# A change to a kernel

A Trainium2 kernel in raw Bass. Each change is traced through the code before it is run; then its result is given, and at the end why.

## The inputs

From the reference program:

~~~python
D_MODEL = 1024
BATCH = 1
SEQ = 1024
DEPTH = 2
N_META = 16
HEAD_DIM = 64
N_HEADS = D_MODEL // HEAD_DIM
N_A_LAYERS = DEPTH // 2
N_B_LAYERS = DEPTH - N_A_LAYERS
DECAY_LORA = 64
ICLR_LORA = 64
VRES_LORA = 32
Q_BLOCK = 128
NORM_EPS = 1e-6
GN_EPS = 64e-5
A_IN_WIDTH = 4 * D_MODEL + DECAY_LORA + ICLR_LORA
kernel_name = "yoco_rwkv7_fox_hybrid"
_drawn_inputs = setup_inputs
def setup_inputs(seed: int = 0) -> dict:
    key = jax.random.key(seed)
    ks = iter(jax.random.split(key, 40))
    D, H, NA, NB = D_MODEL, N_HEADS, N_A_LAYERS, N_B_LAYERS
    def nrm(shape, scale):
        return scale * jax.random.normal(next(ks), shape, jnp.float32)
    def unif(shape):
        return jax.random.uniform(next(ks), shape, jnp.float32, 0.05, 0.95)
    return {
        "x": nrm((BATCH, SEQ, D), 1.0),
        "meta_tokens": nrm((N_META, D), 1.0),
        "a_norm": 1.0 + nrm((NA, D), 0.1),
        "a_w_in": nrm((NA, D, A_IN_WIDTH), D ** -0.5),
        "a_shift_mu": unif((NA, A_IN_WIDTH)),
        "a_vres_down": nrm((NA - 1, D, VRES_LORA), D ** -0.5),
        "a_vres_mu": unif((NA - 1, VRES_LORA)),
        "a_vres_up": nrm((NA - 1, VRES_LORA, D), VRES_LORA ** -0.5),
        "a_vres_bias": 0.5 + nrm((NA - 1, D), 0.1),
        "a_decay_up": nrm((NA, DECAY_LORA, D), 0.5 * DECAY_LORA ** -0.5),
        "a_decay_bias": -0.5 + nrm((NA, D), 0.5),
        "a_iclr_up": nrm((NA, ICLR_LORA, D), ICLR_LORA ** -0.5),
        "a_iclr_bias": nrm((NA, D), 0.1),
        "a_k_k": 0.85 + nrm((NA, D), 0.05),
        "a_k_a": 1.0 + nrm((NA, D), 0.05),
        "a_r_k": nrm((NA, D), 0.1),
        "a_gn_w": 1.0 + nrm((NA, D), 0.1),
        "a_gn_b": nrm((NA, D), 0.02),
        "a_w_out": nrm((NA, D, D), 0.5 * D ** -0.5),
        "kv_norm": 1.0 + nrm((D,), 0.1),
        "kv_w": nrm((D, 2 * D + H), D ** -0.5),
        "kv_f_bias": 3.0 + nrm((H,), 0.5),
        "k_norm": 1.0 + nrm((HEAD_DIM,), 0.1),
        "b_norm": 1.0 + nrm((NB, D), 0.1),
        "b_w_in": nrm((NB, D, 2 * D), D ** -0.5),
        "b_q_norm": 1.0 + nrm((NB, HEAD_DIM), 0.1),
        "b_w_out": nrm((NB, D, D), 0.5 * D ** -0.5),
    }
def setup_inputs(seed=0):
    import zlib
    import numpy as np
    out = dict(_drawn_inputs(seed))
    spreads = {}
    factors = {'meta_tokens': 3.75,
     'a_decay_up': 3.6,
     'a_iclr_bias': 5.31,
     'a_k_k': 8.0,
     'a_k_a': 4.152,
     'a_gn_b': 8.0,
     'kv_norm': 4.775,
     'kv_f_bias': 2.835,
     'k_norm': 8.0,
     'b_norm': 4.862,
     'b_q_norm': 7.581}
    for name, (base, spread) in spreads.items():
        noise = np.random.default_rng([zlib.crc32(name.encode()), seed]).standard_normal(out[name].shape)
        drawn = base * np.exp(spread * noise) if base else spread * noise
        out[name] = __import__('jax').numpy.asarray(drawn.astype(out[name].dtype))
    for name, factor in factors.items():
        out[name] = (out[name] * factor).astype(out[name].dtype)
    return out
~~~

## The kernel

This version passes the check below. Parts that the changes do not touch are left out, as marked.

~~~python
from contextlib import ExitStack
import numpy as np
import concourse.bass as bass
from concourse import mybir
F32 = mybir.dt.float32
F32R = mybir.dt.float32r
BF16 = mybir.dt.bfloat16
ALU = mybir.AluOpType
ACT = mybir.ActivationFunctionType
AX = mybir.AxisListType
P = 128
D = 1024
SEQ = 1024
META = 16
T = SEQ + META
HD = 64
H = D // HD
KO = D // P
SEG = 348
TP = 3 * SEG
# ... lines 21 to 32 left out
SCALE = HD ** -0.5
# ... lines 34 to 49 left out
        self.w_loaded0 = sem("w_loaded0")
        self.w_loaded1 = sem("w_loaded1")
        self.w_scaled = sem("w_scaled")
        self.w_hi = sem("w_hi")
        self.w_half = sem("w_half")
        self.w_lo = sem("w_lo")
        self.proj_done = sem("proj_done")
# ... lines 57 to 67 left out
        self.h_ln = sem("h_ln")
# ... lines 69 to 71 left out
        self.x_lo = sem("x_lo")
# ... lines 73 to 128 left out
        self.rp_ready = sem("rp_ready")
        self.y0_ready = sem("y0_ready")
# ... lines 131 to 152 left out
        self.f_logit = sem("f_logit")
        self.f_abs = sem("f_abs")
        self.f_ln = sem("f_ln")
        self.f_min = sem("f_min")
        self.f_log = sem("f_log")
        self.f_cum = sem("f_cum")
        self.c_scaled = sem("c_scaled")
        self.c_hi = sem("c_hi")
        self.c_lo = sem("c_lo")
        self.c_stored = sem("c_stored")
        self.h_stored = sem("h_stored")
        self.setup_b = sem("setup_b")
        self.setup_bp = sem("setup_bp")
        self.b_done = sem("b_done")
# ... lines 167 to 199 left out
def build(nc, x, meta, rows, w_in, up, w_out, kv_w, f_bias, b_w_in, b_w_out, ident_d, masks_d, levels_d,
          causal_d, out):
    ctx = ExitStack()
    with ctx:
        def sb(name, shape, dt=F32):
            return ctx.enter_context(nc.sbuf_tensor(name, shape, dt))
        S = Signals(lambda name: ctx.enter_context(nc.semaphore(name)))
# ... lines 207 to 230 left out
        EPS_RMS, EPS_GN, LN_BACK = (cst[:, i:i + 1] for i in range(3))
        xh = sb("xh", [P, KO, TP], F32R)
        xl = sb("xl", [P, KO, TP], F32R)
        wr = sb("wr", [P, 2, KO, P])
        wh = sb("wh", [P, 4, KO, P], F32R)
        wl = sb("wl", [P, 4, KO, P], F32R)
# ... lines 237 to 248 left out
        chi, clo = (a[:, 2:4, :, :].rearrange("p s k c -> p (s k c)")[:, 0:TP] for a in (wh, wl))
        ps = ctx.enter_context(nc.psum_tensor("ps", [P, 8, 512], F32))
        at = [0]
# ... lines 252 to 259 left out
        h_t = carve(KO * TP).rearrange("p (k t) -> p k t", k=KO)
# ... lines 261 to 265 left out
        at[0] = 0
        SEG_T = [(0, META + 2 * P)] + [(META + i * P, META + (i + 2) * P) for i in (2, 4, 6)]
        NSEG, SW = len(SEG_T), META + 2 * P
# ... lines 269 to 288 left out
        at[0] = tiles_at
        mut_lo = carve(TP + 1)
        at[0] = front_at
        osq = [carve(TP), carve(TP)]
        at[0] = 0
        kb, qb, zb, vb, bsq, brs, zg = (carve_b(TP) for _ in range(7))
# ... lines 295 to 299 left out
        at[0] = 6 * TP
        f_in = carve_b(TP)
        at[0] += 2 * NT * P
        f_a, f_b = carve_b(TP), carve_b(TP)
        at[0] = 0
        obq = [carve_b(SEQ), carve_b(SEQ)]
        fin = [carve_b(SEQ), carve_b(SEQ)]
# ... lines 307 to 312 stand in the diff
            return params[:, c:c + n]
        def q(i):
            return pp[:, i:i + 1]
        def f32(a):
            return a.bitcast(F32)
        TILE_TOK = [META] + [P] * KO
        TILE_AT = [0] + [META + P * i for i in range(KO)]
        N_A = 1
        N_AO = N_A + 4 * KO
        N_F = N_AO + KO
        N_B = N_F + 1
# ... lines 324 to 336 left out
        L_VROW1, L_K, L_SK, L_Q, L_SQ, L_V, L_VROW0, L_Z = 0, 2, 5, 8, 11, 14, 17, 19
        NCH = 22
        B_G, B_SM, B_ST, B_PV = (0, 1), (2, 3), (4, 5), (6, 7)
# ... lines 340 to 342 left out
        def proj(j, i, *between):
            return [("proj", j, i, 0), *between, ("proj", j, i, 1)]
        def order(e, more):
# ... lines 346 to 380 left out
            steps = [("scores", e, 0)]
            for g in range(len(GROUPS)):
                steps += fill[g]
                if g + 1 < len(GROUPS):
                    steps += [("scores", e, g + 1)]
                steps += [("weighted", e, g)]
            return steps
# ... lines 388 to 394 stand in the diff
                    + [("smax", 0, i) for i in range(5)] + of(3)
                    + [("smax", 0, i) for i in range(5, NS)] + [("maxrow", 0)])
        LEVELS = 6
        B_SY, B_P, B_R, B_M, B_GA = 0, 1, (2, 3), (4, 5), (6, 7)
        S_COLS, Y_AT, META_AT = slice(0, CH), 4 * CH, 6 * CH
        HALVES = (slice(0, CH), slice(CH, P))
        A_BA, A_BR, A_KA, A_KR = (slice(i * CH, (i + 1) * CH) for i in range(4))
# ... lines 402 to 431 left out
        def round_order(s_, early, late, chain, front, weights, store=True):
            steps = [("amat", (0,)), ("tr", (0,))] if early and s_ == 0 else []
            for i in range(8):
                both = ((EARLY[i] if early else []), (LATE[i] if late else []))
                for half in both if i % 2 else both[::-1]:
                    steps += half
                if early and i == 0:
                    steps += [("amat", (1, 2))]
                if front and i == 0:
                    steps += [("low",)]
                if chain:
                    steps += CHAIN[i]
                if early and i == 0:
                    steps += [("tr", (1, 2))]
                if chain and i == 4:
                    steps += [("gn1",)]
                fill = list(FRONT_IN[i]) if front else []
                if i == 5:
                    gn2 = ([("gn2",)] if chain else []) + ([("rsqrt",)] if front or chain else [])
                    fill = gn2[:1] + fill[:1] + gn2[1:] + fill[1:] if chain else fill[:1] + gn2 + fill[1:]
                steps += fill
                if store and i == 2:
                    steps += [("gn3",)]
                if late and i == 7:
                    steps += [("chain", 0)]
                if weights and s_ == 2:
                    steps += {2: [("split", 0, 0)], 3: [("split", 0, 1)], 4: [("split", 1, 0)],
                              6: [("split", 1, 1)], 7: [("upf",)]}.get(i, [])
                if weights and s_ == 3:
                    steps += {0: [("split", 2, 0)], 1: [("split", 2, 1)], 3: [("split", 3, 0)],
                              4: [("split", 3, 1)]}.get(i, [])
            return steps
        def last_round_order():
            steps, row = [], 0
            for st_ in round_order(NSEG - 1, True, True, True, False, False):
                steps.append(st_)
                if st_[0] in ("x", "wu"):
# ... lines 469 to 474 stand in the diff
            sync = sp_
            for dst, src in ((ident[:, :], ident_d), (masks[:, :], masks_d), (levels[:, :], levels_d),
                             (causal_f, causal_d), (fb_in[0:H, :], f_bias)):
                sync.dma_start(dst, src).then_inc(S.consts_loaded, 16)
            sync.dma_start(prow[0:NROWS, :], rows).then_inc(S.rows_loaded, 16)
# ... lines 480 to 484 left out
            def load_w(n, src, slot, wait):
                if wait is not None:
                    sync.wait_ge(S.w_lo, wait)
                    if not isinstance(wait, int):
                        sync.sem_inc(S.w_asked, 1)
                sync.dma_start(wr[:, slot, :, 0:src.shape[2]], src).then_inc(W_LOADED[slot], 16)
# ... lines 491 to 498 left out
            wo = w_out.rearrange("(k p) n -> p k n", p=P)
            for n in (N_AO, N_AO + 1):
                load_w(n, wo[:, :, (n - N_AO) * P:(n - N_AO + 1) * P], n % 2, n)
            sync.wait_ge(S.z_gate, NSEG * KO)
            sync.wait_ge(S.b_tilde, NSEG * KO)
            for k in range(KO):
                sync.wait_ge(S.out_free, NSEG * (k + 2))
# ... lines 506 to 516 stand in the diff
                cols = [sync.snap(p * P + base) for base in (0, D)]
                for j, (w, col) in enumerate(((kvw, cols[0]), (bw, cols[0]), (kvw, cols[1]), (bw, cols[1]))):
                    load_w(None, w[:, :, bass.ds(col, P)], (N_B + j) % 2, 4 * p + N_B + j)
            bwo = b_w_out.rearrange("(k p) n -> p k n", p=P)
            for k in range(2):
                load_w(N_BO + k, bwo[:, :, k * P:(k + 1) * P], (N_BO + k) % 2, N_BO + k)
            sync.wait_ge(S.stacked, 10 * KO)
            for k in range(KO):
                sync.wait_ge(S.ob_free, 2 * k + 3)
                if k >= 2:
                    sync.wait_ge(S.x_lo, 3 * KO + k - 1)
# ... lines 528 to 546 left out
        def _(pool):
# ... lines 548 to 556 left out
            pool.dma_start(xt_scr, h_t.rearrange("p k t -> p (k t)")).then_inc(S.xt_stored, 16)
            def scale_w(slot, gain, loaded, width=P):
                pool.wait_ge(W_LOADED[slot], loaded)
                pool.tensor_tensor(wr[:, slot, :, 0:width], wr[:, slot, :, 0:width],
                                   param(gain, KO).unsqueeze(2).to_broadcast([P, KO, width]),
                                   ALU.mult).then_inc(S.w_scaled, 1)
            def round_pool(p, s_, steps):
                F, n3 = NSEG * p + s_ + 1, NSEG * p + s_ - 3
                s1 = (s_ + 1) % NSEG
                t0, t1 = SEG_T[s1]
                n = t1 - t0
                dst = slice(3 * P - n, 3 * P)
                for st_ in steps:
                    kind = st_[0]
                    if kind in ("k", "v", "r", "z") and st_[1] < 2:
                        continue
                    if kind == "decay":
                        pool.wait_ge(S.cumlog, F + 1)
                        pool.tensor_tensor(lw[:, 0:n], cum[:, 0:n], lw[:, 0:n], ALU.subtract).then_inc(S.cum_before, 1)
                    elif kind == "kraw":
                        pool.wait_ge(S.k_mix, F + 1)
                        pool.wait_ge(S.shifted, 4 * F + 2)
                        pool.wait_ge(S.kk_raw, F + 1)
                        pool.tensor_tensor(kr[:, 0:n], kr[:, 0:n], mix[:, 0:n], ALU.mult).then_inc(S.k_new, 1)
                        pool.wait_ge(S.exp_neg, F + 1)
                        pool.wait_ge(S.k_new, F + 1)
                        if not (isinstance(F, int) and F == 0):
                            pool.wait_ge(S.tr_done, tiles_before(p + (s1 == 0), s1))
                        pool.tensor_tensor(k_t[:, dst], kr[:, 0:n], cum[:, 0:n], ALU.mult).then_inc(S.k_tilde, 1)
                    elif kind == "anorm":
                        pool.wait_ge(S.kk_norm, F + 1)
                        pool.wait_ge(S.kk_sumsq, F + 1)
                        pool.tensor_tensor(sq[:, 0:n], kk[:, 0:n], aa[:, 0:n], ALU.mult).then_inc(S.kk_a, 1)
                        pool.wait_ge(S.kk_a, F + 1)
                        pool.tensor_tensor(b_t[:, dst], sq[:, 0:n], cum[:, 0:n], ALU.mult).then_inc(S.b_tilde, 1)
                    elif kind == "gn3":
                        pair, sg = unit_back(p, s_, 3)
                        g0, g1 = SEG_T[sg]
                        if n3:
                            pool.wait_ge(S.out_stored, 16 * n3)
                            pool.sem_inc(S.out_free, 1)
                        pool.wait_ge(S.out_ready, n3 + 1 + NSEG)
                        pool.dma_start(oa_scr[pair][:, g0:g1], y_t[:, g0:g1]).then_inc(S.out_stored, 16)
            pool.wait_ge(S.xt_stored, 16)
            pool.wait_ge(S.x_lo, KO)
            pool.wait_ge(S.shifted, 1)
            pool.sem_inc(S.out_free, NSEG)
# ... lines 604 to 607 left out
            for p in range(KO - 2):
                round_pool(p, 3, round_order(3, True, True, True, True, True))
                for s_ in range(3):
                    round_pool(p + 1, s_, round_order(s_, True, True, True, True, s_ == 2))
            round_pool(KO - 2, 3, round_order(3, True, True, True, True, True))
            for s_ in range(3):
# ... lines 614 to 620 stand in the diff
            scale_w(N_F % 2, C_KVN, 16 * (N_F // 2 + 1), H)
            pool.wait_ge(S.res_added, KO)
            pool.dma_start(xt_scr, h_t.rearrange("p k t -> p (k t)")).then_inc(S.h_stored, 16)
            def scale_b(q_, j):
# ... lines 625 to 637 stand in the diff
            pool.wait_ge(S.setup_bp, 6)
            for e in range(2):
                pool.memset(f32(qc2[e][HD:HD + 1, :]), 0.0).then_inc(S.setup_bp, 1)
            pool.wait_ge(S.setup_bp, 8)
            pool.wait_ge(S.c_stored, 32)
            pool.sem_inc(S.ob_free, 1)
            def store_ob(p, e):
                pool.wait_ge(S.o_gated, 2 * p + e + 2)
# ... lines 646 to 653 stand in the diff
                scale_b(p + 1, 2)
                if p:
                    store_ob(p - 1, 1)
                scale_b(p + 1, 3)
                store_ob(p, 0)
# ... lines 659 to 661 left out
            pool.wait_ge(S.w_scaled, 1 + 4 * KO)
            pool.sem_inc(S.w_scaled, 1)
# ... lines 664 to 667 left out
        def _(act):
            def split_hi(slot, loaded, scaled, hi_free, width=P, slot_hi=None):
                if scaled is None:
                    act.wait_ge(W_LOADED[slot], loaded)
                else:
                    act.wait_ge(S.w_scaled, scaled)
                if hi_free is not None:
                    act.wait_ge(S.proj_done, hi_free + AFTER_A)
                act.activation(wh[:, slot if slot_hi is None else slot_hi, :, 0:width], wr[:, slot, :, 0:width], ACT.Copy).then_inc(S.w_hi, 1)
            def normalise(r):
                if r == 0:
                    for k in range(KO):
# ... lines 680 to 683 left out
                        act.activation(sq2[k % 2], h_t[:, k, :], ACT.Square).then_inc(S.h_sq, 1)
# ... lines 685 to 687 left out
                act.activation(seg3(rstd), G[0], ACT.Ln, scale=1.0 / D, bias=EPS_RMS).then_inc(S.h_ln, 1)
                act.wait_ge(S.h_ln, r + 1)
                act.activation(rstd, rstd, ACT.Exp, scale=-0.5).then_inc(S.h_rstd, 1)
                for k in range(KO):
                    act.wait_ge(S.xn_mul, KO * r + k + 1)
                    act.activation(xh[:, k, :], sq2[k % 2], ACT.Copy).then_inc(S.x_hi, 1)
            def split_a(q_, j, half, after):
                act.wait_ge(W_LOADED[(N_A + j) % 2], 32 * q_ + 16 * ((N_A + j) // 2 + 1))
                if after is not None:
                    act.wait_ge(S.proj_done, after)
# ... lines 698 to 705 left out
            act.wait_ge(S.x_lo, KO)
            act.dma_start(upall, up).then_inc(S.up_loaded, 16)
            act.wait_ge(S.proj_done, 1)
            act.activation(seg3(mut_lo[:, 1:]), G[0], ACT.Copy, scale=param(C_LORA)).then_inc(S.mu_done, 1)
            act.wait_ge(S.shifted, 1)
            act.activation(lo[0:LORA, :], lo[0:LORA, :], ACT.Tanh).then_inc(S.lora_tanh, 1)
            def split_row(r, k):
                act.wait_ge(O_LOADED[k % 2], 16 * (KO // 2 * (r // 2) + k // 2 + 1))
                src = osq[k % 2] if r == 1 else obq[k % 2]
                act.activation(xh[:, k, 0:src.shape[1]], src, ACT.Copy).then_inc(S.x_hi, 1)
            def round_act_a(p, s_, steps):
# ... lines 717 to 736 left out
                for st_ in steps:
# ... lines 738 to 790 left out
                    elif kind == "rsqrt":
                        norm, group = "kks" in kinds, "gn2" in kinds
# ... lines 793 to 802 left out
                        if norm:
                            act.wait_ge(S.kk_ln, F + 1)
                            act.activation(bon_s, bon_s, ACT.Exp, scale=-0.5, bias=LN_BACK).then_inc(S.kk_rn, 1)
                        if group:
                            act.wait_ge(S.gn_ln, n2 + 2)
                            act.activation(gs, gs, ACT.Exp, scale=-0.5).then_inc(S.gn_rstd, 1)
                    elif kind == "z":
                        mu(3, Q_MUZ)
                    elif kind == "zgate":
                        act.wait_ge(S.shifted, 4 * F + 5)
                        act.wait_ge(S.bonus_sum, F + 1)
                        act.activation(mix[:, 0:n], zz[:, t0:t1], ACT.Tanh, scale=0.5).then_inc(S.z_tanh, 1)
                    elif kind == "tr":
                        for i, (j, u) in enumerate(t for t in tiles(s_) if (t[0] == 2) == (st_[1] == (0,))):
                            act.wait_ge(S.tr_done, NT * p + u + 1)
                            act.activation(rows2[s_ % 2][:, j, 0:4, :].rearrange("p a t -> p (a t)"), ps[:, B_R[1 - i], :],
                                           ACT.Copy).then_inc(S.rows_ready, 1)
                    elif kind == "x":
# ... lines 821 to 823 left out
                        if l == 0:
                            act.wait_ge(X_DONE[h], level(pu, su, l) + 1)
                            got = ps[:, B_M[1], 0:nb * CH].rearrange("p (x t) -> p x t", t=CH)
                            act.activation(xs[:, 1, 0:nb, :], got, ACT.Copy).then_inc(X_COPIED[h], 1)
                    elif kind == "q":
                        n_j = len(tiles(s_))
                        act.wait_ge(S.q_done, n0 + 1)
                        act.activation(rows2[s_ % 2][:, 0:n_j, R_Q, :],
                                       ps[:, B_R[0], 0:n_j * P].rearrange("p (j t) -> p j t", t=P),
                                       ACT.Copy).then_inc(S.q_copied, 1)
# ... lines 834 to 839 left out
                    elif kind == "mm":
# ... lines 841 to 846 left out
                        act.activation(y_t[:, m0:m0 + 2 * P].rearrange("p (j c t) -> p j c t", j=2, c=2), got[:, :, :, 2, :],
                                       ACT.Copy).then_inc(S.y0_ready, 1)
# ... lines 849 to 863 left out
            for p in range(KO - 2):
                round_act_a(p, 3, round_order(3, True, True, True, True, True))
                for s_ in range(3):
                    round_act_a(p + 1, s_, round_order(s_, True, True, True, True, s_ == 2))
            round_act_a(KO - 2, 3, round_order(3, True, True, True, True, True))
            for s_ in range(3):
                round_act_a(KO - 1, s_, round_order(s_, True, True, True, True, False))
            for n in (N_AO, N_AO + 1):
                split_hi(n % 2, 16 * (n // 2 + 1), None, N_AO)
# ... lines 873 to 879 stand in the diff
                n = N_AO + m + 2
                if m < KO - 2:
                    split_hi(n % 2, 16 * (n // 2 + 1), None, n - 1)
                act.wait_ge(S.res_added, m + 1)
                if m >= 3:
                    act.wait_ge(S.h_acc, m - 2)
# ... lines 886 to 901 stand in the diff
                act.activation(wh[:, (N_B + j) % 2, :, :], wr[:, (N_B + j) % 2, :, :], ACT.Copy).then_inc(S.w_hi, 1)
            def round_act(p, steps, c_next):
                first = p < 0
                for st_ in steps:
                    kind = st_[0]
                    if kind == "wsplit":
                        if p == KO - 1:
                            act.wait_ge(W_LOADED[(N_BO + 1) % 2], 16 * ((N_BO + 1) // 2 + 1))
                            act.wait_ge(S.b_done, NCH * KO - 2)
# ... lines 911 to 914 left out
                    elif kind == "orow":
                        if st_[1] == 0:
                            act.wait_ge(S.b_done, NCH * KO - 2)
                        split_row(3, st_[1])
                    elif kind == "proj":
# ... lines 920 to 926 left out
                        if half == 0:
                            continue
                        act.wait_ge(S.b_done, n_ + 1)
                        if i == 0 and not first:
                            if j < 2:
# ... lines 932 to 938 stand in the diff
                            if j:
                                act.wait_ge(S.b_done, chunk(p, L_SK) + 3)
                            act.activation(bsq, (kb, qb)[j], ACT.Square).then_inc(S.hn_sq, 1)
                    elif kind == "sumsq":
                        j, i = st_[1:]
                        local = (L_SK, L_SQ)[j] + i
                        n_ = chunk(p, local)
                        act.wait_ge(S.b_done, n_ + 1)
                        if i == 0 and not (first and j == 0):
                            act.wait_ge(S.hn_full, 2 * p + 2 + j)
                        act.activation(brs[:, i * SEG:(i + 1) * SEG], ps[:, B_G[local % 2], 0:SEG], ACT.Ln,
                                       scale=1.0 / HD, bias=EPS_RMS).then_inc(S.b_evac, 1)
                    elif kind == "den":
                        n_ = 2 * (p - st_[1]) + st_[1]
                        if n_ >= 0:
                            act.wait_ge(S.pv_read, 2 * n_ + 2)
                            act.activation(den[head(st_[1]), :], den[head(st_[1]), :], ACT.Ln).then_inc(S.d_ln, 1)
                            if ("rsq", 1 - st_[1]) not in steps:
# ... lines 957 to 962 stand in the diff
                        act.activation(brs, brs, ACT.Exp, scale=-0.5).then_inc(S.hn_rstd, 1)
                        n_ = 2 * p - 1 + j
                        if ("den", 1 - j) in steps and n_ >= 0:
                            act.wait_ge(S.d_ln, n_ + 1)
                            act.activation(den[head(1 - j), :], den[head(1 - j), :], ACT.Exp, scale=-1.0)\
                                .then_inc(S.d_recip, 1)
                    elif kind == "stackk":
# ... lines 970 to 977 left out
                        act.activation(ka[e][d, :], kb[d, :], ACT.Copy).then_inc(S.st_hi, 1)
                    elif kind == "stackq":
# ... lines 980 to 983 left out
                        act.activation(qa[e][d, :], qb[d, :], ACT.Copy).then_inc(S.st_hi, 1)
                    elif kind == "vrow":
                        e, i = st_[1:]
                        local = (L_VROW0, L_VROW1)[e] + i
                        act.wait_ge(S.b_done, chunk(p, local) + 1)
# ... lines 989 to 991 left out
                        bank = ps[:, B_G[local % 2], :]
                        if i == 0:
                            act.activation(vflat[e][:, 0:7, c], bank[:, 0:7 * HD].rearrange("p (t c) -> p t c", c=HD),
                                           ACT.Copy).then_inc(S.b_evac, 1)
# ... lines 996 to 999 left out
                    elif kind == "gate":
                        act.wait_ge(S.o_gated, 2 * p + 1)
                        act.wait_ge(S.b_evac, chunk(p - 1, L_Z) + 3)
                        act.activation(zg, zb, ACT.Tanh, scale=0.5).then_inc(S.bz_tanh, 1)
                    elif kind == "maxrow":
                        e = st_[1]
                        q_ = p + 1 - e
                        for a in range(2):
                            act.wait_ge(S.m_row_done, 4 * q_ + 2 * e + a + 1)
                            act.activation(qb2[e][HD:HD + 1, META + a * 512:META + (a + 1) * 512], ps[0:1, B_SM[a], :],
                                           ACT.Copy, scale=-1.0).then_inc(S.m_row, 1)
                    elif kind == "scores":
                        e, g = st_[1:]
                        for i, w in enumerate(GROUPS[g]):
# ... lines 1014 to 1018 left out
                            act.activation(pt[n_ % 4][0:n_k, 0:n_q], ps[0:n_k, B_ST[i], 0:n_q], ACT.Exp,
                                           scale=SCALE).then_inc(S.p_exp, 1)
                    elif kind == "weighted":
# ... lines 1022 to 1024 left out
                        if kt == 4 * qb_ + 4:
# ... lines 1026 to 1031 left out
                            act.activation(den[b, c], ps[o, B_PV[qb_], :], ACT.Copy).then_inc(S.pv_read, 1)
# ... lines 1033 to 1051 left out
        def _(dve):
            def split_lo(slot, n, width=P, raw=None):
                dve.wait_ge(S.w_hi, n + 1)
                dve.tensor_tensor(wl[:, slot, :, 0:width], wr[:, slot if raw is None else raw, :, 0:width],
                                  f32(wh[:, slot, :, 0:width]), ALU.subtract).then_inc(S.w_lo, 1)
# ... lines 1057 to 1143 left out
            def round_dve_a(p, s_, steps):
# ... lines 1145 to 1161 left out
                for st_ in steps:
# ... lines 1163 to 1249 left out
                    elif kind == "x" and st_[1]:
# ... lines 1251 to 1259 left out
                        else:
                            for c, hc in enumerate(HALVES):
                                hs = HALVES[1 - c]
                                add = dve.tensor_tensor(xs[hc, 0, 0:nb, :], got[hs, 1], xs[hs, 1, 0:nb, :], ALU.add)
                            add.then_inc(X_COPIED[h], 1)
                    elif kind == "mm":
# ... lines 1266 to 1269 left out
                        dve.wait_ge(S.y0_ready, n1 + 1)
# ... lines 1271 to 1276 left out
                        dve.tensor_tensor(nd.rearrange("p (j c) t -> p j c t", j=2), got[:, :, :, 3, :],
                                          pc[:, 4 * su + 2:4 * su + 6].rearrange("p (j c) -> p j c", j=2).unsqueeze(3)
                                          .to_broadcast([P, 2, 2, CH]), ALU.mult).then_inc(S.nd_ready, 1)
                        r_ = ar[:, 1, c0:c0 + 2 * P].rearrange("p (j c t) -> p j c t", j=2, c=2)
                        dve.tensor_tensor(r_, got[:, :, :, 1, :], r_, ALU.add).then_inc(S.rp_ready, 1)
                    elif kind == "chain":
# ... lines 1283 to 1285 left out
                        if k < 15:
                            dve.wait_ge(S.s_done, 15 * pp_ + k + 1)
                            dve.wait_ge(S.nd_ready, n_c + 1)
                            dve.scalar_tensor_tensor(st[:, (k + 1) % 8, :], ps[:, B_SY, S_COLS], pc[:, k + 2:k + 3],
                                                     nd[:, st_[1], :], ALU.mult, ALU.add).then_inc(S.s_ready, 1)
                    elif kind == "y":
                        m0 = META + 2 * P * unit_back(p, s_, 2)[1]
                        dve.wait_ge(S.y_done, n2 + 1)
                        dve.wait_ge(S.y0_ready, n2 + 1)
                        dve.tensor_tensor(y_t[:, m0:m0 + 2 * P], ps[:, B_SY, Y_AT:Y_AT + 2 * P], y_t[:, m0:m0 + 2 * P],
                                          ALU.add).then_inc(S.y_added, 1)
                    elif kind == "gn1":
                        g0, g1 = SEG_T[(s_ - 2) % NSEG]
                        dve.wait_ge(S.gn_mean, n2 + 1)
                        dve.scalar_tensor_tensor(y_t[:, g0:g1], ps[:, B_GA[1], 0:g1 - g0], -1.0 / HD, y_t[:, g0:g1],
                                                 ALU.mult, ALU.add).then_inc(S.gn_centred, 1)
                    elif kind == "gn3":
# ... lines 1303 to 1305 left out
                        dve.tensor_tensor(y_s, y_s, gsq[:, 0:g1 - g0], ALU.mult).then_inc(S.gn_scaled, 1)
# ... lines 1307 to 1326 left out
            for n in (N_AO, N_AO + 1):
                split_lo(n % 2, n)
            dve.wait_ge(S.b_tilde, NSEG * KO)
            dve.wait_ge(S.z_gate, NSEG * KO)
            for a in osq:
                dve.memset(a[:, T:TP], 0.0).then_inc(S.setup_dve, 1)
# ... lines 1333 to 1345 stand in the diff
                    split_lo((N_AO + m) % 2, N_AO + m + 2)
                if m:
                    dve.wait_ge(S.h_sq, KO + m + 1)
                    if m > 1:
# ... lines 1350 to 1357 stand in the diff
            dve.tensor_scalar(seg3(f_in[0:H, :]), g[0:H], fb_in[0:H, :], None, ALU.add).then_inc(S.f_logit, 1)
# ... lines 1359 to 1378 stand in the diff
            def round_dve(p, steps):
                for st_ in steps:
                    kind = st_[0]
                    if kind == "wsplit":
                        if p == KO - 1:
                            split_lo((N_BO + 1) % 2, N_BO + 1)
                        else:
                            split_lo(N_B % 2, 4 * p + 8 + N_B)
                    elif kind == "orow":
                        split_row(3, st_[1])
                    elif kind == "proj":
# ... lines 1390 to 1395 stand in the diff
                        dve.scalar_tensor_tensor((kb, qb)[j], (kb, qb)[j], param((C_KN, C_QN)[j]), brs, ALU.mult,
                                                 ALU.mult).then_inc(S.hn_full, 1)
                    elif kind == "stackk":
                        e = st_[1]
                        q_ = p + 1 - e
                        d, o = slice(e * HD, (e + 1) * HD), slice((1 - e) * HD, (2 - e) * HD)
                        dve.wait_ge(S.st_hi, 4 * q_ + 2 * e + 1)
                        dve.tensor_tensor(ka[e][o, :], kb[d, :], f32(ka[e][d, :]), ALU.subtract).then_inc(S.stacked, 1)
# ... lines 1404 to 1413 left out
                    elif kind == "gate":
                        dve.wait_ge(S.bz_tanh, p + 1)
                        dve.scalar_tensor_tensor(zg, zg, 1.0, zb, ALU.add, ALU.mult).then_inc(S.bz_gate, 1)
# ... lines 1417 to 1438 left out
                    elif kind == "gated":
                        b, q_ = head(st_[1]), p - st_[1]
                        n_ = 2 * q_ + st_[1]
                        if n_ >= 0:
# ... lines 1443 to 1448 left out
                            dve.tensor_tensor(ob[b, :], ob[b, :], zg[b, META:T], ALU.mult).then_inc(S.o_gated, 1)
# ... lines 1450 to 1456 left out
            for m in range(KO):
                dve.wait_ge(S.proj_done, AFTER_A + N_B + m + 1)
# ... lines 1459 to 1462 left out
                dve.tensor_tensor(fin[m % 2], ps[:, g:g + 2, :].rearrange("p b c -> p (b c)"), hres[m % 2],
                                  ALU.add).then_inc(S.fin_sum, 1)
# ... lines 1465 to 1467 left out
        def _(pe):
            def products(group, slot, width=P, segs=3, seg=SEG, channels=range(KO)):
                for c in range(segs):
                    acc = group[0:width, c, 0:seg]
                    t = slice(c * seg, (c + 1) * seg)
                    for k in channels:
                        pe.matmul(acc, wh[:, slot, k, 0:width], xh[:, k, t], start=(k == 0), stop=False)
                        pe.matmul(acc, wl[:, slot, k, 0:width], xh[:, k, t], start=False, stop=False)
                        mm = pe.matmul(acc, wh[:, slot, k, 0:width], xl[:, k, t], start=False, stop=(k == KO - 1))
                return mm
# ... lines 1478 to 1511 left out
            def round_pe_a(p, s_, steps):
# ... lines 1513 to 1535 left out
                for st_ in steps:
# ... lines 1537 to 1746 left out
                    elif kind == "y":
                        pp_, u_ = unit_back(p, s_, 2)
                        pe.wait_ge(S.s_ready, 15 * pp_ + min(4 * u_ + 4, 15))
                        pe.wait_ge(S.rp_ready, n2 + 1)
                        pe.sem_inc(S.begun, 1)
                        for i in range(4):
                            c0 = (2 * u_ + 1) * P + i * CH
                            for e in range(2):
                                mm = pe.matmul(ps[head(e), B_SY, Y_AT + i * CH:Y_AT + (i + 1) * CH],
# ... lines 1756 to 1761 stand in the diff
                            pe.wait_ge(S.y_added, n2 + 1)
                            if "v" in kinds:
                                pe.wait_ge(S.shifted, 4 * F + 3)
                            pe.matmul(ps[:, B_GA[1], 0:g1 - g0], head_ones[:, :], y_t[:, g0:g1], start=True, stop=True)\
                                .then_inc(S.gn_mean, 1)
# ... lines 1767 to 1777 left out
            for p in range(KO - 2):
                round_pe_a(p, 3, round_order(3, True, True, True, True, True))
                for s_ in range(3):
                    round_pe_a(p + 1, s_, round_order(s_, True, True, True, True, s_ == 2))
            round_pe_a(KO - 2, 3, round_order(3, True, True, True, True, True))
            for s_ in range(3):
# ... lines 1784 to 1823 stand in the diff
                        if i == 0 and st_[3] == 0:
                            pe.wait_ge(S.w_lo, 4 * p + 4 + N_B + j + 2)
                        t = slice(i * SEG, (i + 1) * SEG)
                        half = st_[3]
                        for k in range(4 * half, 4 * half + 4):
                            pe.matmul(bank[:, 0:SEG], wh[:, slot, k, :], xh[:, k, t], start=(k == 0), stop=False)
# ... lines 1830 to 1832 left out
                        if half:
                            mm.then_inc(S.b_done, 1)
                    elif kind == "sumsq":
                        if i == 0:
                            pe.wait_ge(S.hn_sq, 2 * p + 3 + j)
                        pe.matmul(bank[:, 0:SEG], head_ones[:, :], bsq[:, i * SEG:(i + 1) * SEG], start=True, stop=True)\
                            .then_inc(S.b_done, 1)
                    elif kind == "vrow":
                        d = slice(j * HD, (j + 1) * HD)
                        if i == 0:
                            pe.wait_ge(S.b_evac, chunk(p - j, L_V) + 3)
# ... lines 1844 to 1847 left out
                        mm.then_inc(S.b_done, 1)
                    elif kind == "smax":
# ... lines 1850 to 1853 left out
                        bank = ps[:, B_SM[i % 2], :]
# ... lines 1855 to 1982 left out
~~~

## The check

Each version is built for the chip and then run in the instruction-level simulator with its race detector on. The run must end, and the outputs must be finite and agree with the reference within bounds. A version can fail by a data race, a semaphore race, a deadlock, NaN or inf, wrong values, a read of memory that it has not written, or a refusal by the build. The simulator fills memory that was never written with NaN and refuses most reads of bytes that still belong to an earlier tile. The race detector takes semaphore waits and drains, with what follows from them, as order. Queue order serves between TensorE's matmuls and transposes, except in the row-tile case below; on another engine it does not order a compute instruction's write after an earlier compute instruction's read, whatever the distance. It also counts as data races, when nothing orders them, two engines on one PSUM bank and 32-partition quadrant, reads included; two matmuls from different row tiles of one tiling mode into one bank and quadrant; and two Pool instructions in which different Q7 cores both read or both write the same 16 partitions, the cores being counted from each operand's start partition. A wait on an engine's compute instruction covers its earlier compute instructions. Most reads of SBUF or PSUM bytes last written under another tensor's name are refused, padding included.

## Change 1, to the kernel above

~~~diff
--- before.py
+++ after.py
@@ -307,6 +307,7 @@
         fo = [carve_b(SEQ).rearrange("p (t c) -> p t c", t=KO) for _ in range(2)]
         hres = [carve_b(SEQ), carve_b(SEQ)]
         G = [ps[:, 0:3, 0:SEG], ps[:, 3:6, 0:SEG]]
+        GO = [ps[:, 1:4, 0:SEG], ps[:, 4:7, 0:SEG]]
         def seg3(a):
             return a.rearrange("p (c t) -> p c t", c=3)
         def param(c, n=1):
@@ -388,7 +389,7 @@
         def first_round():
             def of(j):
                 return sum([proj(j, i) for i in range(3)], [])
-            return (of(0) + [("sumsq", 0, i) for i in range(3)] + [("rsq", 0), ("norm", 0)]
+            return (of(0) + [("sumsq", 0, i) for i in range(3)] + [("rsq", 0), ("norm", 0), ("forget",)]
                     + of(1) + [("sumsq", 1, i) for i in range(3)] + [("rsq", 1), ("norm", 1)]
                     + [("stackk", 0)] + proj(2, 0) + proj(2, 1) + [("stackq", 0)] + proj(2, 2)
                     + [("vrow", 0, i) for i in range(2)]
@@ -469,6 +470,14 @@
                     steps.append(("orow", row))
                     row += 1
             return steps
+        def tail_order():
+            pieces = [("ao", m, k) for k in range(KO - 1) for m in range(2)]
+            steps = []
+            for st_ in round_order(1, False, False, True, False, False):
+                steps.append(st_)
+                if st_[0] in ("chain", "y", "gn1"):
+                    steps.append(pieces.pop(0))
+            return steps + pieces
         block = ctx.enter_context(nc.Block())
         @block.sync
         def _(sp_):
@@ -506,11 +515,14 @@
                 if k >= 2:
                     sync.wait_ge(S.x_lo, KO + k - 1)
                 sync.dma_start(osq[k % 2][:, 0:T], oa_scr[k][:, 0:T]).then_inc(O_LOADED[k % 2], 16)
+                if k in (3, 4):
+                    n = N_AO + k - 1
+                    load_w(n, wo[:, :, (k - 1) * P:k * P], n % 2, n)
             for m in range(KO):
                 if m >= 2:
                     sync.wait_ge(XT_LOADED[m % 2], 16 * (m // 2))
                 sync.dma_start(h_t[:, m, :], xt_scr[:, m * TP:(m + 1) * TP]).then_inc(XT_LOADED[m % 2], 16)
-            for m in range(2, KO):
+            for m in range(4, KO):
                 load_w(N_AO + m, wo[:, :, m * P:(m + 1) * P], (N_AO + m) % 2, N_AO + m)
             load_w(N_F, kvw[:, :, 2 * D:2 * D + H], N_F % 2, N_F)
             with sync.Fori(0, KO) as p:
@@ -614,7 +626,7 @@
                 round_pool(KO - 1, s_, round_order(s_, True, True, True, True, False))
             round_pool(KO - 1, NSEG - 1, last_round_order())
             round_pool(KO, 0, round_order(0, False, True, True, False, False))
-            round_pool(KO, 1, round_order(1, False, False, True, False, False))
+            round_pool(KO, 1, tail_order())
             round_pool(KO, 2, round_order(2, False, False, False, False, False))
             pool.wait_ge(S.out_stored, 16 * NSEG * KO)
             pool.sem_inc(S.out_free, 1)
@@ -625,13 +637,14 @@
                 scale_w((N_B + j) % 2, (C_KVN, C_BN)[j % 2], 32 * q_ + 16 * ((N_B + j) // 2 + 1))
             scale_b(0, 0)
             scale_b(0, 1)
+            scale_b(0, 2)
             pool.wait_ge(S.c_lo, 1)
             pool.dma_start(c_scr[:, 0, :], f32(chi[0:H, :])).then_inc(S.c_stored, 16)
             pool.wait_ge(S.c_stored, 16)
             pool.dma_start(c_scr[:, 1, :], f32(clo[0:H, :])).then_inc(S.c_stored, 16)
             pool.wait_ge(S.h_stored, 16)
             pool.wait_ge(S.x_lo, 3 * KO)
-            pool.wait_ge(S.w_scaled, 3)
+            pool.wait_ge(S.w_scaled, 4)
             for e in range(2):
                 for a in (kb2[e], qb2[e], qc2[e]):
                     pool.memset(f32(a[EXTRA, :]), 1.0).then_inc(S.setup_bp, 1)
@@ -646,8 +659,7 @@
                 pool.dma_start(ob_scr[p][head(e), :], ob[head(e), :]).then_inc(S.ob_stored, 16)
                 pool.wait_ge(S.ob_stored, 16 * (2 * p + e) + 16)
                 pool.sem_inc(S.ob_free, 1)
-            for j in range(2, 4):
-                scale_b(0, j)
+            scale_b(0, 3)
             scale_b(1, 0)
             for p in range(KO - 1):
                 scale_b(p + 1, 1)
@@ -873,7 +885,7 @@
             act.wait_ge(S.setup_dve, 26)
             round_act_a(KO - 1, NSEG - 1, last_round_order())
             round_act_a(KO, 0, round_order(0, False, True, True, False, False))
-            round_act_a(KO, 1, round_order(1, False, False, True, False, False))
+            round_act_a(KO, 1, tail_order())
             round_act_a(KO, 2, round_order(2, False, False, False, False, False))
             split_row(1, KO - 1)
             for m in range(KO):
@@ -886,16 +898,8 @@
                 act.activation(sq2[m % 2] if m else rstd, h_t[:, m, :], ACT.Square).then_inc(S.h_sq, 1)
             n = N_F
             split_hi(n % 2, None, 1, n - 1, H)
+            split_hi((N_B + 0) % 2, None, 2, N_B - 2)
             normalise(1)
-            split_hi((N_B + 0) % 2, None, 2, N_B - 2)
-            act.wait_ge(S.f_logit, 1)
-            act.activation(f_a[0:H, :], f_in[0:H, :], ACT.Abs).then_inc(S.f_abs, 1)
-            act.wait_ge(S.f_abs, 1)
-            act.activation(f_a[0:H, :], f_a[0:H, :], ACT.Exp, scale=-1.0).then_inc(S.f_abs, 1)
-            act.wait_ge(S.f_abs, 2)
-            act.activation(f_a[0:H, :], f_a[0:H, :], ACT.Ln, bias=1.0).then_inc(S.f_ln, 1)
-            act.wait_ge(S.c_scaled, 1)
-            act.activation(chi[0:H, :], f_b[0:H, :], ACT.Copy).then_inc(S.c_hi, 1)
             def split_b(p, j):
                 act.wait_ge(S.w_scaled, 4 * p + 6 + j)
                 act.wait_ge(S.b_done, NCH * p + (15, 20, 25, 31)[j])
@@ -932,7 +936,8 @@
                                 act.wait_ge(S.stacked, 10 * p + (6, 10)[j])
                             elif j == 3:
                                 act.wait_ge(S.bz_gate, p + 1)
-                        act.activation((kb, qb, vb, zb)[j][:, i * SEG:(i + 1) * SEG], ps[:, B_G[(i + (L_K, L_Q, L_V, L_Z)[j]) % 2], 0:SEG],
+                        bank = i if first and j == 0 else B_G[(i + (L_K, L_Q, L_V, L_Z)[j]) % 2]
+                        act.activation((kb, qb, vb, zb)[j][:, i * SEG:(i + 1) * SEG], ps[:, bank, 0:SEG],
                                        ACT.Copy).then_inc(S.b_evac, 1)
                         if i == 2 and j < 2:
                             act.wait_ge(S.b_evac, n_ + 1)
@@ -957,6 +962,15 @@
                                 act.wait_ge(S.d_ln, n_ + 1)
                                 act.activation(den[head(st_[1]), :], den[head(st_[1]), :], ACT.Exp, scale=-1.0)\
                                     .then_inc(S.d_recip, 1)
+                    elif kind == "forget":
+                        act.wait_ge(S.f_logit, 1)
+                        act.activation(f_a[0:H, :], f_in[0:H, :], ACT.Abs).then_inc(S.f_abs, 1)
+                        act.wait_ge(S.f_abs, 1)
+                        act.activation(f_a[0:H, :], f_a[0:H, :], ACT.Exp, scale=-1.0).then_inc(S.f_abs, 1)
+                        act.wait_ge(S.f_abs, 2)
+                        act.activation(f_a[0:H, :], f_a[0:H, :], ACT.Ln, bias=1.0).then_inc(S.f_ln, 1)
+                        act.wait_ge(S.c_scaled, 1)
+                        act.activation(chi[0:H, :], f_b[0:H, :], ACT.Copy).then_inc(S.c_hi, 1)
                     elif kind == "rsq":
                         j = st_[1]
                         act.wait_ge(S.b_evac, chunk(p, (L_SK, L_SQ)[j]) + 3)
@@ -1333,13 +1347,13 @@
             dve.wait_ge(S.setup_dve, 26)
             round_dve_a(KO - 1, NSEG - 1, last_round_order())
             round_dve_a(KO, 0, round_order(0, False, True, True, False, False))
-            round_dve_a(KO, 1, round_order(1, False, False, True, False, False))
+            round_dve_a(KO, 1, tail_order())
             round_dve_a(KO, 2, round_order(2, False, False, False, False, False))
             split_row(1, KO - 1)
             for m in range(KO):
                 dve.wait_ge(S.proj_done, AFTER_A + N_AO + m + 1)
                 dve.wait_ge(XT_LOADED[m % 2], 16 * (m // 2 + 1))
-                dve.scalar_tensor_tensor(seg3(h_t[:, m, :]), G[(N_AO + m) % 2], 0.5, seg3(h_t[:, m, :]), ALU.mult,
+                dve.scalar_tensor_tensor(seg3(h_t[:, m, :]), GO[(N_AO + m) % 2], 0.5, seg3(h_t[:, m, :]), ALU.mult,
                                          ALU.add)\
                     .then_inc(S.res_added, 1)
                 if m + 2 < KO:
@@ -1350,8 +1364,8 @@
                         dve.wait_ge(S.h_acc, m - 1)
                     dve.tensor_tensor(rstd, rstd, sq2[m % 2], ALU.add).then_inc(S.h_acc, 1)
             split_lo(N_F % 2, N_F, H)
+            split_lo(N_B % 2, N_B)
             normalise(1)
-            split_lo(N_B % 2, N_B)
             dve.wait_ge(S.x_lo, 3 * KO)
             dve.wait_ge(S.proj_done, AFTER_A + N_F + 1)
             g = G[N_F % 2]
@@ -1359,20 +1373,6 @@
             dve.memset(vflat[0][:, :, HD:], 1.0).then_inc(S.setup_b, 1)
             dve.memset(vflat[1][:, :, 0:HD], 1.0).then_inc(S.setup_b, 1)
             dve.memset(f_b[0:H, :], 1.0).then_inc(S.setup_b, 1)
-            dve.wait_ge(S.f_logit, 1)
-            dve.wait_ge(S.f_abs, 1)
-            dve.tensor_scalar(f_in[0:H, :], f_in[0:H, :], 0.0, None, ALU.min).then_inc(S.f_min, 1)
-            dve.wait_ge(S.f_min, 1)
-            dve.wait_ge(S.f_ln, 1)
-            dve.tensor_tensor(f_in[0:H, :], f_in[0:H, :], f_a[0:H, :], ALU.subtract).then_inc(S.f_log, 1)
-            dve.wait_ge(S.f_log, 1)
-            dve.wait_ge(S.setup_b, 3)
-            dve.tensor_tensor_scan(f_a[0:H, :], f_b[0:H, :], f_in[0:H, :], 0.0, ALU.mult, ALU.add).then_inc(S.f_cum, 1)
-            dve.wait_ge(S.f_cum, 1)
-            dve.tensor_scalar(f_b[0:H, :], f_a[0:H, :], -1.0 / SCALE, None, ALU.mult).then_inc(S.c_scaled, 1)
-            dve.wait_ge(S.c_hi, 1)
-            dve.tensor_tensor(clo[0:H, :], f_b[0:H, :], f32(chi[0:H, :]), ALU.subtract).then_inc(S.c_lo, 1)
-            dve.wait_ge(S.c_lo, 1)
             dve.memset(mpart, MASKED).then_inc(S.setup_b, 1)
             dve.wait_ge(S.setup_b, 4)
             dve.sem_inc(S.o_gated, 1)
@@ -1390,6 +1390,21 @@
                         j, i, half = st_[1:]
                         if i == 0 and j < 3 and half == 0:
                             split_lo((N_B + j + 1) % 2, 4 * p + 4 + N_B + j + 1)
+                    elif kind == "forget":
+                        dve.wait_ge(S.f_logit, 1)
+                        dve.wait_ge(S.f_abs, 1)
+                        dve.tensor_scalar(f_in[0:H, :], f_in[0:H, :], 0.0, None, ALU.min).then_inc(S.f_min, 1)
+                        dve.wait_ge(S.f_min, 1)
+                        dve.wait_ge(S.f_ln, 1)
+                        dve.tensor_tensor(f_in[0:H, :], f_in[0:H, :], f_a[0:H, :], ALU.subtract).then_inc(S.f_log, 1)
+                        dve.wait_ge(S.f_log, 1)
+                        dve.wait_ge(S.setup_b, 3)
+                        dve.tensor_tensor_scan(f_a[0:H, :], f_b[0:H, :], f_in[0:H, :], 0.0, ALU.mult, ALU.add).then_inc(S.f_cum, 1)
+                        dve.wait_ge(S.f_cum, 1)
+                        dve.tensor_scalar(f_b[0:H, :], f_a[0:H, :], -1.0 / SCALE, None, ALU.mult).then_inc(S.c_scaled, 1)
+                        dve.wait_ge(S.c_hi, 1)
+                        dve.tensor_tensor(clo[0:H, :], f_b[0:H, :], f32(chi[0:H, :]), ALU.subtract).then_inc(S.c_lo, 1)
+                        dve.wait_ge(S.c_lo, 1)
                     elif kind == "norm":
                         j = st_[1]
                         dve.wait_ge(S.hn_rstd, 2 * p + 3 + j)
@@ -1756,6 +1771,14 @@
                                                st[head(e), (4 * u_ + i) % 8, :], ar[head(e), 1, c0:c0 + CH], start=True,
                                                stop=True, skip_group_check=True)
                         mm.then_inc(S.y_done, 1)
+                    elif kind == "ao":
+                        m, k = st_[1:]
+                        if k == 0 and m == 0:
+                            pe.wait_ge(S.w_lo, N_AO + 3)
+                            pe.wait_ge(S.rp_ready, NSEG * KO)
+                            pe.wait_ge(S.y0_ready, NSEG * KO)
+                        pe.wait_ge(S.x_lo, KO + k + 1)
+                        products(GO[(N_AO + m) % 2], (N_AO + m) % 2, channels=[k])
                     elif kind in ("gn1", "gn2"):
                         g0, g1 = SEG_T[(s_ - 2) % NSEG]
                         if kind == "gn1":
@@ -1784,40 +1807,47 @@
                 round_pe_a(KO - 1, s_, round_order(s_, True, True, True, True, False))
             round_pe_a(KO - 1, NSEG - 1, last_round_order())
             round_pe_a(KO, 0, round_order(0, False, True, True, False, False))
-            round_pe_a(KO, 1, round_order(1, False, False, True, False, False))
+            round_pe_a(KO, 1, tail_order())
             round_pe_a(KO, 2, round_order(2, False, False, False, False, False))
-            pe.wait_ge(S.w_lo, N_AO + 3)
             pe.wait_ge(S.gn_rstd, NSEG * KO)
             pe.wait_ge(S.gn_centred, NSEG * KO + 1)
-            for k in range(KO):
-                pe.wait_ge(S.x_lo, KO + k + 1)
-                for n in (N_AO, N_AO + 1):
-                    mm = products(G[n % 2], n % 2, channels=[k])
-                    if k == KO - 1:
-                        mm.then_inc(S.proj_done, 1)
+            pe.wait_ge(S.x_lo, 2 * KO)
+            for n in (N_AO, N_AO + 1):
+                products(GO[n % 2], n % 2, channels=[KO - 1]).then_inc(S.proj_done, 1)
             for m in range(2, KO):
                 n = N_AO + m
                 pe.wait_ge(S.w_lo, n + 2)
                 if m >= 2:
                     pe.wait_ge(S.res_added, m - 1)
-                products(G[n % 2], n % 2).then_inc(S.proj_done, 1)
+                products(GO[n % 2], n % 2).then_inc(S.proj_done, 1)
             pe.wait_ge(S.res_added, KO)
             pe.wait_ge(S.h_acc, KO - 1)
             over(G[0], all_ones[:, :], rstd).then_inc(S.h_sumsq, 1)
-            pe.wait_ge(S.w_lo, N_F + 2)
+            pe.wait_ge(S.w_lo, N_B + 2)
+            pe.wait_ge(S.h_ln, 2)
             for k in range(KO):
                 pe.wait_ge(S.x_lo, 2 * KO + k + 1)
                 mm = products(G[N_F % 2], N_F % 2, H, channels=[k])
-            mm.then_inc(S.proj_done, 1)
+                if k == KO - 1:
+                    mm.then_inc(S.proj_done, 1)
+                for i in range(3):
+                    t = slice(i * SEG, (i + 1) * SEG)
+                    pe.matmul(G[0][:, i, :], wh[:, N_B % 2, k, :], xh[:, k, t], start=(k == 0), stop=False)
+                    pe.matmul(G[0][:, i, :], wl[:, N_B % 2, k, :], xh[:, k, t], start=False, stop=False)
+                    mm = pe.matmul(G[0][:, i, :], wh[:, N_B % 2, k, :], xl[:, k, t], start=False, stop=(k == KO - 1))
+                    if k == KO - 1:
+                        mm.then_inc(S.b_done, 1)
             def round_pe(p, steps):
                 first = p < 0
                 for st_ in steps:
                     kind = st_[0]
+                    if first and st_[0:2] == ("proj", 0):
+                        continue
                     if kind in ("proj", "sumsq", "vrow"):
                         j, i = st_[1:3]
                         local = {"proj": (L_K, L_Q, L_V, L_Z), "sumsq": (L_SK, L_SQ), "vrow": (L_VROW0, L_VROW1)}[kind][j] + i
                         bank = ps[:, B_G[local % 2], :]
-                        if not (first and local < L_K + 2) and st_[3:] != (1,):
+                        if st_[3:] != (1,):
                             pe.wait_ge(S.b_evac, chunk(p, local) - 1)
                     if kind == "proj":
                         slot = (N_B + j) % 2
~~~

### Trace

1. Diff in order.
 - `GO`: views of PSUM banks 1-3 and 4-6.
 - `first_round`: `("forget",)` after `("norm", 0)`.
 - `tail_order`: 14 `("ao", m, k)` pieces, k = 0..6, put into round (KO, 1).
 - sync: weight loads N_AO+2 and N_AO+3 move into the row loop at k = 3, 4.
 - Pool: tail order; `scale_b(0, 2)` before the `c_lo` wait; `w_scaled` 3 becomes 4.
 - ACT: tail order; split of N_B before `normalise(1)`; the forget chain moves into the round; K chunks of the first round come from banks 0-2.
 - DVE: tail order; `GO` in the residual; `split_lo` of N_B earlier; forget chain moved.
 - PE: `ao` kind; last channel after round (KO, 2); N_F and N_B products interleaved per channel; `("proj", 0, ...)` skipped in the first round; the `b_evac` exemption goes.

2. Constants: N_A = 1, N_AO = 33, N_F = 41, N_B = 42. Slots: 33→1, 34→0, 41→1, 42→0, 43→1, 44→0. PE waits `S.w_lo, N_AO + 3` = 36 for splits 33 and 34, so after split n the count `w_lo` is n+2.

3. Do the early loads overwrite `wr` too soon? At k = 3, n = 35 goes to slot 1 after `w_lo` 35, which is split 33 done. At k = 4, n = 36 goes to slot 0 after `w_lo` 36, split 34 done. `split_lo` waits `w_hi`, so ACT's read is covered as well. Both splits stand ahead of `last_round_order` on ACT and DVE, so sync is not stuck on the tail. Loads per slot keep their order, so the `W_LOADED` counts hold.

4. Do the tail products collide in PSUM? m = 0 uses GO[1], banks 4-6; m = 1 uses GO[0], banks 1-3. The chain and y use bank 0, gn1 uses `B_GA[1]` = 7. The first piece waits `rp_ready` and `y0_ready` at 32, the last evacuations of the mm results on DVE and ACT. The bank of gn2 is in lines left out. Each accumulation group has its three banks to itself among the printed writers, and k = 7 closes it after `x_lo` 2*KO. The start flag on k = 0 clears only its own bank, per the Trainium skill's PSUM page.

5. Can the tail pieces starve? A piece waits `x_lo` KO+k+1, k ≤ 6. Row 6 needs `out_free` 4*8 = 32: 4 at the start plus 28 by n3 = 28, which is 4*7+3-3, the last round of pair 7. That is before round (KO, 1). ACT, DVE and Pool have no branch for `ao` in the printed lines and skip it.

6. Residual: DVE reads `GO[(N_AO + m) % 2]`, the banks PE wrote, after `proj_done`. Reuse at m ≥ 2 waits `res_added` m-1. `over(G[0], ...)` in banks 0-2 waits `res_added` KO. This closes.

7. N_B accumulates into G[0], banks 0-2, which ACT's `Ln` reads in `normalise(1)`. PE's `S.h_ln, 2` closes that. N_F goes to G[1], banks 3-5. The three b_done increments give chunks 0, 1, 2, and ACT evacuates banks 0, 1, 2 by `bank = i`. The next PE step, sumsq i = 0 (local 5, bank 1, chunk 3), waits `b_evac` 2: bank 1 is evacuated. Local 6, bank 0, waits 3. These agree.

8. Early N_B split: ACT writes wh[0], last read by product 40. `S.res_added` 8 in the loop above covers it. DVE's wl[0] is covered by `proj_done` for m = 7.

9. Pool: `scale_b(0, 2)` needs load 44, which waits `w_lo` 44, split 42. DVE now issues that before `normalise(1)`, so no cycle appears with `c_lo`. Pool's scaled counts are 1 (N_F), 2, 3, 4, matching the new wait.

10. Which waits left ACT with the moved forget block? `S.f_logit, 1`, `S.f_abs, 1`, `S.f_abs, 2` and `S.c_scaled, 1`. The first was more than a forget matter: DVE increments `f_logit` after `proj_done, AFTER_A + N_F + 1`, so it told ACT that the N_F products were done. Those products read wh[1] (41 % 2). Which ACT write relied on it?

11. The next user of wh[1] is j = 1, N_B+1 = 43. The split there is likely `split_b(-1, 1)`, which waits `w_scaled` 4*(-1)+6+1 = 3 and `b_done` 22*(-1)+20 = -2, which is already true. Then it writes `wh[:, (N_B + j) % 2, :, :]`, that is wh[1].

12. Where is it called in the first round? ACT's `proj` lines 920-926 are left out. But the rest of the branch, from `if half == 0: continue` on, is printed and has no split. DVE issues the matching `split_lo((N_B + j + 1) % 2, ...)` at i == 0, half == 0 with j = 0. So on ACT the call must lie among those seven lines, ahead of the printed `act.wait_ge(S.b_done, n_ + 1)`. An extra wait hidden there cannot be excluded, but before the change none was needed, and the diff adds none.

13. Could another wait cover it? `w_scaled` 3 follows load 43, which waits `w_lo` 43, the split of N_F: that orders DVE's read of wr, not PE's read of wh. `normalise(1)` on ACT waits `xn_mul` from DVE, whose printed chain has no PE product in it. `h_ln` runs from ACT to PE, the wrong way. `forget` now comes after the whole of proj 0 and norm 0.

14. Timeline: ACT issues the x_hi copy of k = 7, then at once the write of wh[1] with all eight channels. PE at k = 7 first waits `x_lo` 2*KO+8, which DVE raises only after that copy. So PE's reads of `wh[:, 1, 7, 0:H]` are yet to start when ACT may write, with nothing ordering them. N_F reads columns 0:16 of all 128 partitions and the write covers 0:128, so the bytes overlap. If the write lands first, the forget logits take the Q weights of `b_w_in`, but the detector reports the access first.

15. DVE's counterpart, wl[1], is safe: DVE waits `proj_done` for N_F before the first round.

16. Forget chain: f_in starts at 6*TP, the place of zg. ACT's first zg write comes in a later round, after its own `c_scaled` wait, so the scan's read is ordered. f_b's 1.0 memset still precedes the scan by `setup_b` 3. The mpart memset now precedes the chain; its address is not printed, so overlap with f_a or f_b stays open.

17. Weighing: steps 3 to 9 close. Step 11's write of wh[1] against PE's N_F reads has lost its only printed order, on every schedule. The remaining doubt is the seven left-out lines. The forecast is a data race in SBUF between ACT and PE.

Verdict before the run: it fails with a data race (chance of passing: 12 in 100).

### Result

The version passed the check. It also gave the right result on a Trainium2 chip.

## Why change 1 passed

A near version failed with a data race:

~~~text
RaceCondition: Serialization hazard (Pool instruction with Q7 core 4 writing SBUF partitions 64-79 then Pool instruction with Q7 core 0 writing SBUF partitions 64-79): the earlier instruction is Pool instruction #207 and engine Pool is only synchronized with Pool instructions through #206 when the current instruction issues; two Q7 cores both reading, or both writing, the same 16 SBUF partitions at the same time can corrupt data and hang the Pool engine (seen on trn2 hardware). Make the Pool engine wait for the earlier instruction's completion before it issues the current one.
Earlier instruction:
[cut]
~~~

From that version to this one:

~~~diff
--- before.py
+++ after.py
@@ -645,5 +645,5 @@
             pool.wait_ge(S.h_stored, 16)
             pool.wait_ge(S.x_lo, 3 * KO)
-            pool.wait_ge(S.w_scaled, 3)
+            pool.wait_ge(S.w_scaled, 4)
             for e in range(2):
                 for a in (kb2[e], qb2[e], qc2[e]):
~~~

The place that could most easily have broken is on Pool. `scale_b(0, 2)` now comes before the setup memsets. It is a Pool `tensor_tensor` on `wr` over all 128 partitions from start 0, so core 4 writes partitions 64-79. The first six memsets write `EXTRA` of `kb2`, `qb2` and `qc2`; the value of `EXTRA` is not printed. Two later ones write the row `HD:HD+1`, which starts at partition 64, but they come after `pool.wait_ge(S.setup_bp, 6)`, which also covers the earlier `scale_b(0, 2)`.

The wait `pool.wait_ge(S.w_scaled, 4)` keeps the two apart. The scaling of N_F raises the count to 1, and `scale_b(0, 0)`, `(0, 1)` and `(0, 2)` raise it to 2, 3 and 4. At 4 the third `scale_b` has completed.

The near version waits for 3. Its message says that Pool was synchronized through #206 and not with #207, and names core 4, then core 0, writing 64-79. The wait for 4 adds only the completion of `scale_b(0, 2)`, so that is the earlier instruction. The later one must be among the six `EXTRA` memsets, since the wait for `setup_bp` 6 orders the rest; by the message, `EXTRA` then starts at partition 64. The two write different tensors; the shared partitions make the hazard. The old kernel also waited for 3, but there only three scalings came before the memsets.

The rule comes from the check's terms and the message. The Trainium skill's GPSIMD page adds that consecutive Pool instructions are no barrier between cores.

The trace in hindsight. Step 9 read the new wait only as a count: "matching the new wait". It did not ask which hazard the wait closes. Laying `scale_b(0, 2)` beside its next Pool neighbours, a start of 0 against the start of `EXTRA`, would have raised the question.

Steps 12 to 14 and 17 were wrong to call the write of wh[1] unordered on every schedule. Step 11 took the write of wh[1] for `split_b(-1, 1)`, but that call is not printed: in the first round it is `split_hi((N_B + 1) % 2, None, 3, N_B)`. Step 13 overlooked the wait in `split_hi`, `act.wait_ge(S.proj_done, hi_free + AFTER_A)`. With `hi_free` = N_B it waits for `AFTER_A + N_F + 1`, the increment that PE puts on the last N_F product, so that wait covers every N_F read of wh[1]. The call stands ahead of the first chunk's wait, where step 12 put it, and is ordered by its own wait. Losing `f_logit` therefore did not prove a race. The passing run reported none, and the same bytes gave the right result on the chip.

To carry over. When a Pool instruction is moved ahead of others that start at a different partition, count the semaphore up to that instruction, and check that the next wait reaches the count before another core writes the same 16 partitions.
